# A change to a kernel

A Trainium2 kernel in raw Bass. Each change is traced through the code before it is run; then its result is given, and at the end why.

## The inputs

From the reference program:

~~~python
D_MODEL = 1024
BATCH = 1
SEQ = 512
DEPTH = 1
SSD_HEADS = 8
SSD_HEAD_DIM = 64
SSD_D = SSD_HEADS * SSD_HEAD_DIM
SSD_GROUPS = 2
SSD_STATE = 128
SSD_CONV = 4
SSD_CHUNK = 128
SSD_CONV_DIM = SSD_D + 2 * SSD_GROUPS * SSD_STATE
SSD_COLS = SSD_D + SSD_CONV_DIM + SSD_HEADS
RWKV_HEADS = 8
RWKV_HEAD_DIM = 64
RWKV_D = RWKV_HEADS * RWKV_HEAD_DIM
DECAY_LORA = 64
AAA_LORA = 64
GATE_LORA = 128
RWKV_COLS = 3 * RWKV_D + DECAY_LORA + AAA_LORA + GATE_LORA
RWKV_GN_EPS = 64e-5
D_MIX = SSD_D + RWKV_D
D_IN = SSD_COLS + RWKV_COLS
D_FF = 2816
FFN_CONV = 3
NORM_EPS = 1e-6
D_BRANCH = 512
N_BRANCHES = 3
EPS = 1e-6
GMLP_CHUNK = 128
GMLP_GROUPS = 4
GMLP_GDIM = D_BRANCH // GMLP_GROUPS
GLA_HEADS = 4
GLA_DK = D_BRANCH // 2 // GLA_HEADS
GLA_DV = D_BRANCH // GLA_HEADS
GLA_GATE_RANK = 16
GLA_GATE_TAU = 16.0
GLA_CHUNK = 64
DSA_HEADS = 4
DSA_HDIM = D_BRANCH // DSA_HEADS
DSA_IDX_HEADS = 4
DSA_IDX_DIM = 64
DSA_QBLOCK = 128
DSA_TOPK_MAX = 256
N_BUCKETS = 32
N_GROUPS = 4
def setup_inputs(seed=0):
    out = dict(first_inputs(seed))
    for name, value in second_inputs(seed + 1).items():
        if name != "x":
            out[name + "_2"] = value
    return out
def setup_inputs(seed=0):
    import zlib
    import numpy as np
    out = dict(_drawn_inputs(seed))
    spreads = {}
    factors = {'ssd_conv_b': 2.832,
     'rwkv_w2': 8.0,
     'rwkv_a0': 3.484,
     'rwkv_k_k': 3.451,
     'rwkv_ln_w': 3.072,
     'rwkv_ln_b': 6.892,
     'ffn_conv_b': 3.131,
     'b_mod_2': 4.463,
     'g_norm1_2': 3.131,
     'g_norm2_2': 3.572,
     'gmlp_ln_g_2': 8.0,
     'gmlp_ln_b_2': 27.74,
     'gmlp_b_s_2': 7.537,
     'gla_w_gate2_2': 4.394,
     'gla_b_gate_2': 8.0,
     'gla_norm_g_2': 8.0,
     'dsa_qnorm_g_2': 8.0,
     'dsa_knorm_g_2': 8.0,
     'rel_bias_2': 7.124,
     'b_branch_gate_2': 8.0,
     'b_group_2': 33.08,
     'b_router_2': 37.333}
    for name, (base, spread) in spreads.items():
        noise = np.random.default_rng([zlib.crc32(name.encode()), seed]).standard_normal(out[name].shape)
        drawn = base * np.exp(spread * noise) if base else spread * noise
        out[name] = __import__('jax').numpy.asarray(drawn.astype(out[name].dtype))
    for name, factor in factors.items():
        out[name] = (out[name] * factor).astype(out[name].dtype)
    return out
~~~

## The kernel

This version passes the check below. Parts that the changes do not touch are left out, as marked.

~~~python
from contextlib import ExitStack
import numpy as np
import concourse.bass as bass
from concourse import mybir
F32 = mybir.dt.float32
F32R = mybir.dt.float32r
I32 = mybir.dt.int32
ALU = mybir.AluOpType
ACT = mybir.ActivationFunctionType
AX = mybir.AxisListType
T = 512
P = 128
NT = T // P
# ... lines 14 to 36 left out
XS, BM, CM, DT, WA, GL, RR, KK_, VV, ZZ, N_PROJ = 0, 4, 6, 8, 9, 10, 11, 15, 19, 23, 28
# ... lines 38 to 44 left out
CONSTS, N_CONST = layout(
    [("ident", P), ("ones", P), ("blk64", P), ("flip", P), ("strict64", P), ("incl64", P), ("incl128", P),
     ("level0t", P)] + [(f"level{k}", P) for k in range(7)] +
    [("carry64", T), ("carry128", T), ("sel16", NE * P), ("bucket", 2 * T), ("neg128", P)])
SMALL, N_SMALL = layout(
    [("g_pre_mix", KT), ("g_post_mix", KT), ("g_pre_ffn", KT), ("g_post_ffn", KT),
     ("conv_w", 4 * 8), ("conv_b", 8), ("dt_bias", 1), ("a_log", 1), ("d_skip", 4), ("ssd_norm", 4),
     ("mu", 14), ("w0", 4), ("a0", 4), ("k_k", 4), ("k_a", 4), ("r_k", 4), ("ln_w", 4), ("ln_b", 4),
# ... lines 53 to 60 left out
def build(nc, units, fixed, x, skew, out):
    ctx = ExitStack()
    with ctx:
# ... lines 64 to 76 left out
        def sem(name):
            if name not in sems:
                sems[name] = ctx.enter_context(nc.semaphore(name))
            return sems[name]
        def C(name, rows=P, a=0, b=None):
            o, w = CONSTS[name]
            return fix[0:rows, C0 + o + a:C0 + o + (w if b is None else b)]
        def S(name, j=0, n=1, rows=P):
            o, _ = SMALL[name]
            return fix[0:rows, S0 + o + j:S0 + o + j + n]
# ... lines 87 to 100 left out
        def bank_of(what, k=0):
            return place[what, k][0]
        def filled(eng, what, k=0, it=None):
            b, n, per = place[what, k]
            eng.wait_ge(full[b], n + 1 if it is None else it * per + (n + 1))
        def emptied(eng, what, k=0, it=None):
            b, n, per = place[what, k]
            eng.wait_ge(free[b], n + 1 if it is None else it * per + (n + 1))
        def freed(what, k=0):
# ... lines 110 to 113 left out
            def link(self, ins):
                self.n += 1
                ins.then_inc(self.sem, 1)
                self.eng.wait_ge(self.sem, self.n if self.it is None else self.it * self.per + self.n)
# ... lines 118 to 123 left out
        def part(name, off, cols, base=None):
            return nc.alloc_sbuf_tensor_at(name, [P, cols], F32R, offset=(arena_at if base is None else base) + 4 * off)
# ... lines 126 to 144 left out
        YM = N_PROJ * PADW
        WK = YM + 8 * T
        def proj(t, r0=0, r1=P, shift=0):
# ... lines 148 to 154 left out
        w_in1 = Weights("w_in1", WK + 4096)
# ... lines 156 to 176 left out
        k_strict, k_incl, k_level0t = [C(name, b=CH) for name in ("strict64", "incl64", "level0t")]
        k_ident, k_level0, k_level5 = [C(name, a=CH) for name in ("strict64", "incl64", "level0t")]
# ... lines 179 to 260 left out
        one_ka = small(4)
# ... lines 262 to 264 left out
        sel4 = small(1)
# ... lines 266 to 281 left out
        token = small(4).bitcast(I32)
# ... lines 283 to 298 left out
        def _(pe):
            chunk = [0]
            def mm(o, l, r, start=True, stop=True):
                return nc.tensor.matmul(o, l, r, start=start, stop=stop)
            def tr(o, i):
                k = i.shape[0]
                return nc.tensor.transpose(o, i, C("ident", k, 0, k))
# ... lines 306 to 313 left out
            def take(weights, it=None, per=0):
                q = chunk[0]
                chunk[0] += 1
                pe.wait_ge(sem("split_ready"), q + 1 if it is None else it * per + (q + 1))
                return weights.slot(q)
            def norm_sum(what, srcs, ones, ready, b=4):
                o = open_(what, 0, b)
                for k, src in enumerate(srcs):
                    pe.wait_ge(*ready(k))
                    last = mm(o, ones, src, k == 0, k == len(srcs) - 1)
                close(last, what)
            n_rs = [0]
            def token_sums(what, srcs, ready, b=4):
                o = open_(what, 0, b)
                for k, src in enumerate(srcs):
                    pe.wait_ge(*ready(k))
                    for j in range(4):
                        last = mm(o[32 * j:32 * j + 32, 0:P], C("ones", P, 0, 32), src[:, j * P:(j + 1) * P],
                                  k == 0, k == len(srcs) - 1)
                close(last, what)
            def spread_rs(what, b=4):
                n_rs[0] += 1
                pe.wait_ge(sem("rstd_ready"), n_rs[0])
                o = open_(("rs", what), 0, b)
                for j in range(4):
                    last = mm(o[:, j * P:(j + 1) * P], C("ident", P, 32 * j, 32 * j + 1).to_broadcast([P, P]), v_rs[:, 0:P])
                close(last, ("rs", what))
            def tile_of(w, nk, width, col, rhs, o, first, ready=None):
                hi, lo = [part_.rearrange("p (k c) -> p k c", k=nk) for part_ in w]
                c = slice(col, col + P)
                for k in range(nk):
                    if ready:
                        pe.wait_ge(sem(ready), k + 1)
                    begun = mm(o, hi[:, k, c], rhs.hi(k), k == 0, False)
                    if first and k == 0:
                        begun.then_inc(sem("split_used"), 1)
# ... lines 350 to 357 stand in the diff
                    t0 += 1
            def modulation(i):
                if i:
                    emptied(pe, "mod_rows", i - 1)
                    if i == 1:
                        pe.wait_ge(sem("sel_ready"), 1)
                    for j in range(2):
                        c = MOD_COLS + 2 * (i - 1) + j
                        last = mm(PSB[7][:, c:c + 1], mod_rows[:, j * P:(j + 1) * P], sel4[:, :])
                    if i == N_MOD1:
                        last.then_inc(sem("mod_ready"), 1)
                        return
                rows_of_unit(i, W_MOD_UNIT + i, 7)
            def rows_of_unit(i, u, b):
                pe.wait_ge(sem(f"weights{u % RING}_loaded"), 16 * (u // RING + 1))
                w = ring[:, u % RING, :].rearrange("p (k c) -> p k c", k=KT)
                o = open_("mod_rows", i, b)
                for r in range(2):
                    for j in range(4):
                        k = 2 * j + r
                        last = mm(o[32 * j:32 * j + 32, 0:256], csil[:, k:k + 1].to_broadcast([P, 32]), w[:, k, :],
                                  r == 0, r == 1)
                close(last, "mod_rows", i)
            def last_rows(g, j):
                rows_of_unit(N_MOD1 + 2 * g + j, W_MOD2_UNITS[g] + j, 5 + j)
            def last_columns(g):
                o = open_("mod_columns", g, 7)
                for j in range(2):
                    emptied(pe, "mod_rows", N_MOD1 + 2 * g + j)
                    for c in range(2):
                        last = mm(o[:, 2 * j + c:2 * j + c + 1], mod_rows2[g][j][:, c * P:(c + 1) * P], sel4[:, :])
                close(last, "mod_columns", g)
            pe.wait_ge(sem("ident_loaded"), 16)
            pe.wait_ge(sem("x_loaded"), 16 * NT)
            for k in range(KT):
                o = open_("x", k, k % 4)
                for t in range(NT):
                    last = tr(o[:, t * P:(t + 1) * P], A(XT + t * D + k * P, P))
# ... lines 396 to 408 stand in the diff
                o = open_("xs_tm", t, t)
                for k in range(4):
                    last = tr(o[:, k * P:(k + 1) * P], proj(XS + k)[:, t * P:(t + 1) * P])
                close(last, "xs_tm", t)
            def prepare(m, step, b):
                c = slice(m * P, (m + 1) * P)
                if step == 1:
                    pe.wait_ge(sem("tanh_ready"), 1)
                    close(mm(open_("a_low", m, b), M("wa2", CH, P)[:, c], proj(WA, CH, P)), "a_low", m)
                if step == 2:
                    close(mm(open_("w_low", m, b), M("wa2", 0, CH)[:, c], A(TW, T, 0, CH)), "w_low", m)
                if step == 3:
                    pe.wait_ge(sem("sq_kk"), m + 1)
                    o = open_("kk_sums", m, b)
                    for t in range(NT):
                        last = mm(o[:, 2 * t:2 * t + 2], pr_P[:, t * P:(t + 1) * P], C("blk64")[:, 0::CH])
                    close(last, "kk_sums", m)
                if step == 4:
                    norm_sum(f"sum_bonus{m}", [pr_INV], C("blk64"), lambda _: (sem("bonus_in"), m + 1), b)
                if step == 5:
                    pe.wait_ge(sem("kk_rs_ready"), m + 1)
                    o = open_("kk_rs", m, b)
                    for t in range(NT):
                        for e in range(2):
                            last = mm(o[rows_of(e), t * P:(t + 1) * P], kk_rs[:, 2 * t + e:2 * t + e + 1].to_broadcast([P, CH]),
                                      C("ident"))
                    close(last, "kk_rs", m)
            prepare(0, 1, 4)
            for i in range(2):
                o = open_("b_tm", i, 5 + i)
                for t in range(2):
                    for g in range(2):
                        last = tr(o[:, (t * 2 + g) * P:(t * 2 + g + 1) * P],
# ... lines 442 to 459 left out
            def cs_row(h):
                close(mm(open_("cs_row", h, 5 + h % 2), C("sel16", 8, h * P, (h + 1) * P), ym(5, 0, 8)), "cs_row", h)
            o = open_("chunk_decay", 0, 7)
            for h in range(8):
                last = mm(o[:, h * NT:(h + 1) * NT], C("sel16", 8, h * P, (h + 1) * P), ym(5, 0, 8)[:, P - 1::P])
# ... lines 465 to 509 left out
            for m in range(4):
                pe.wait_ge(sem("pair_ready"), m + 1)
                o = open_("last_decay", m, 0)
                for e in range(2):
                    for i in range(2):
                        last = mm(o[rows_of(i), e * NT:(e + 1) * NT], C("ident")[:, rows_of(e)],
# ... lines 516 to 609 left out
                for e in range(2):
                    for i in range(2):
                        mm(c8(o)[rows_of(i), 4 * e:4 * e + 4, :], C("ident")[:, rows_of(e)], chunks(proj(RR + m), i), True, False)
# ... lines 613 to 640 left out
            def sum_y(m):
                emptied(pe, ("rwkv_y", 0), m)
                norm_sum(f"sum_y{m}", [ew(m)], C("blk64"),
                         lambda _: (freed(("rwkv_y", 1), m), place[("rwkv_y", 1), m][1] + 1), 4 + m % 2)
            for m in range(4):
# ... lines 646 to 650 left out
                for t in range(NT):
                    for i in range(2):
                        q, cn = rows_of(i), 2 * t + i
                        for e in range(2):
                            b = 4 * e + t
                            last = mm(c8(o[i])[rows_of(e), t, :], C("ident")[q, q], c8(proj(KK_ + m))[q, b, :], True, cn == 0)
# ... lines 657 to 668 left out
            for m in range(4):
                pe.wait_ge(sem("sq_y"), m + 1)
                for t in range(NT):
                    c = 2 * (m * NT + t)
                    last = mm(o[:, c:c + 2], proj(VV + m)[:, t * P:(t + 1) * P], C("blk64")[:, 0::CH])
            close(last, "head_squares")
            pe.wait_ge(sem("head_rs_ready"), 1)
            for m in range(4):
                o = open_("y_rs", m, m)
                for t in range(NT):
                    for e in range(2):
                        c = 2 * (m * NT + t) + e
                        last = mm(o[e * CH:(e + 1) * CH, t * P:(t + 1) * P],
                                  head_rs[:, c:c + 1].to_broadcast([P, CH]), C("ident"))
# ... lines 683 to 686 left out
            project("mix", 4, w_out1, y1, ready="y_ready")
            def sums(what, names, ready):
                token_sums(what, names, lambda k: (sem(ready), k + 1))
# ... lines 690 to 696 left out
            def up(kind, phase, sub, it=None, ready=None):
                for i in range(4):
# ... lines 699 to 701 left out
                    close(tile_of(w, KT, P, 0, in_ff, o, True, None if i else ready), kind + "_up", k)
# ... lines 703 to 711 left out
            def gated(kind, n):
# ... lines 713 to 720 left out
                chunk[0] += 12 * (times - 1)
# ... lines 722 to 725 left out
            up("ffn", "first", 0, ready="ffn_in_ready")
# ... lines 727 to 732 left out
            for i in range(2):
                close(mm(open_("bias_row", i, 6 + i)[0:4, :], S("rel_bias", 0, 4), C("bucket", P, i * T, (i + 1) * T)),
# ... lines 735 to 738 left out
            project("p2", 1, w_in2, in2, MISC, ready="h_ready")
# ... lines 740 to 742 left out
            project("p2", 4, w_in2, in2)
# ... lines 744 to 748 left out
            project("p2", 3, w_in2, in2, 8)
            norm_sum("gmlp_mean", [p2(AV + k) for k in range(4)], C("ones"), lambda k: (free[bank_of("p2", AV + k)], place["p2", AV + k][1] + 1))
            project("p2", 2, w_in2, in2, 14)
            sums("gmlp_var", [A(g_SQ + k * T) for k in range(4)], "sq_gmlp")
            project("p2", 1, w_in2, in2, 18)
            spread_rs("gmlp_var")
            project("p2", 1, w_in2, in2, 22)
# ... lines 756 to 764 left out
            for g in range(4):
                o = open_("mixed", g, 4 + g)
                for t in range(NT):
                    c = slice(t * P, (t + 1) * P)
                    mm(o[:, c], A(g_VT, 2048)[:, t * T + g * P:t * T + (g + 1) * P], A(g_WS)[:, g * P:(g + 1) * P], True, False)
                    last = mm(o[:, c], C("ones"), M("b_s")[:, g * P:(g + 1) * P], False, True)
# ... lines 771 to 835 left out
            def spread(what, i, rs):
                o = open_(what, i, 4 + i % 4)
                for j in range(4):
                    last = mm(o[:, j * P:(j + 1) * P], C("ident", P, 32 * j + i, 32 * j + i + 1).to_broadcast([P, P]), rs)
# ... lines 840 to 887 left out
            def logits(hh, t):
# ... lines 889 to 893 left out
                close(mm(o[:, 0:n], C("flip"), A(d_HK[hh] + 384 - t * P, n), False, True), ("logits", hh), t)
# ... lines 895 to 930 left out
            def statistics(k):
# ... lines 932 to 934 left out
                return mm(o_route[32:64, :], C("ones")[:, 0:32], A(SQ2 + k * T), k == 0, k == KT - 1)
# ... lines 936 to 960 left out
            mm(o[:, 0:16], C("incl128"), hot16, True, False)
            mm(o[:, 0:16], C("ones"), pre[:, 0:16], False, True)
            close(mm(o[:, 16:20], C("ones"), pre[:, 16:20]), "rank")
            for i in range(2):
                emptied(pe, "mod_columns", i)
                o = open_("gt2_row", i, 6 + i)
                for k in range(4):
                    last = mm(o[:, k * P:(k + 1) * P], mod[:, 40 + 4 * i + k:41 + 4 * i + k].to_broadcast([P, P]), C("ident"))
# ... lines 969 to 1029 left out
        def _(act):
# ... lines 1031 to 1036 left out
                f(v_rs[:, 0:P], v_tmp[:, 0:P], ACT.Sqrt).then_inc(sem("rstd_ready"), 1)
            n_x, n_hi = [0], [0]
            def squares_of_x(dst, name, term=None):
                for k in range(KT):
                    if term:
                        emptied(act, term, k)
                    else:
                        act.wait_ge(sem("x_updated"), n_x[0] + k + 1)
                    f(dst(k), res[:, k, :], ACT.Square).then_inc(sem(name), 1)
                n_x[0] += 0 if term else KT
            def round_hi(tiles, what, shift=None):
                for k in range(KT):
                    if k < KT - 1:
                        act.wait_ge(sem("scaled"), n_hi[0] + k + 1)
                    else:
                        emptied(act, ("rs", what))
                    if shift is None:
                        f(tiles.hi(k), tiles.raw(k), ACT.Copy).then_inc(sem("hi_rounded"), 1)
                    else:
                        f(tiles.hi(k), tiles.raw(k), ACT.Identity, bias=shift(k)).then_inc(sem("hi_rounded"), 1)
                n_hi[0] += KT - 1
            def evac(what, k, o, i=None, func=ACT.Copy, **kw):
                filled(act, what, k)
                f(o, PSB[bank_of(what, k)] if i is None else i, func, **kw).then_inc(freed(what, k), 1)
            act.dma_start(fix[:, 0:2 * P], fixed[:, 0:2 * P]).then_inc(sem("ident_loaded"), 16)
            act.dma_start(fix[:, S0:M0], fixed[:, S0:M0]).then_inc(sem("params_loaded"), 16)
            act.wait_ge(sem("x_loaded"), 16 * NT)
            act.dma_start(fix[:, 2 * P:S0], fixed[:, 2 * P:S0]).then_inc(sem("fixed_loaded"), 16)
            act.dma_start(fix[:, M0:N_FIX], fixed[:, M0:N_FIX]).then_inc(sem("fixed_loaded"), 16)
            for k in range(KT):
                evac("x", k, res[:, k, :])
            rstd()
            act.wait_ge(sem("params_loaded"), 16)
# ... lines 1070 to 1076 stand in the diff
                    f(proj(XS + t - 10), proj(XS + t - 10), ACT.Silu).then_inc(sem("xbc_ready"), 1)
                if t == 18:
                    f(expA[:, :], S("a_log"), ACT.Exp).then_inc(sem("exp_a_ready"), 1)
                    act.wait_ge(sem("dt_abs_ready"), 1)
                    f(ym(4, 0, 8), ym(3, 0, 8), ACT.Exp, scale=-1.0).then_inc(sem("dt_exp_ready"), 1)
                if t == 20:
                    act.wait_ge(sem("to_end_ready"), 1)
                    f(ym(3, 0, 8), ym(3, 0, 8), ACT.Exp).then_inc(sem("to_end_exp_ready"), 1)
            act.wait_ge(sem("mixed"), 2)
            f(A(TW, T, 0, CH), proj(WA, 0, CH), ACT.Tanh).then_inc(sem("tanh_ready"), 1)
            f(proj(GL), proj(GL), ACT.Sigmoid).then_inc(sem("sigmoid_ready"), 1)
            def prepare(m, step):
                if step == 1:
                    if m == 0:
                        act.wait_ge(sem("mixed"), 14)
                    f(pr_P, proj(KK_ + m), ACT.Square, scale=S("k_k", m)).then_inc(sem("sq_kk"), 1)
                    f(pr_KK, proj(KK_ + m), ACT.Copy, scale=S("k_k", m)).then_inc(sem("kk_scaled"), 1)
                    evac("a_low", m, pr_B, None, ACT.Sigmoid, bias=S("a0", m))
                    emptied(act, "a_low", m)
                    f(pr_INV, pr_B, ACT.Identity, scale=S("k_a", m), bias=one_ka[:, m:m + 1]).then_inc(sem("ka_ready"), 1)
                if step == 2:
                    evac("w_low", m, pr_W, None, ACT.Sigmoid, bias=S("w0", m))
                if step == 4:
                    act.wait_ge(sem("kk_inverted"), m + 1)
                    f(kk_rs, kk_rs, ACT.Sqrt).then_inc(sem("kk_rs_ready"), 1)
                if step == 5:
                    act.wait_ge(sem("log_sums_ready"), m + 1)
                    filled(act, f"sum_bonus{m}")
                    f(pr_INV, pr_P, ACT.Exp, scale=EXP_HALF).then_inc(sem("exp_pair"), 1)
                    f(pr_P, pr_P, ACT.Exp, scale=-EXP_HALF).then_inc(sem("exp_pair"), 1)
            prepare(0, 1)
            for i in range(2):
                evac("b_tm", i, A(s_BT + i * T))
# ... lines 1110 to 1273 left out
            def gate(n, m):
# ... lines 1275 to 1282 left out
                evac(("gates", n), m, sig[n][m % b], None, ACT.Sigmoid, bias=S("b_branch", n * KT + m))
# ... lines 1284 to 1353 left out
        def _(dve):
# ... lines 1355 to 1360 left out
            def ts(o, a, s1, s2=None, op0=ALU.mult, op1=None):
                return V.tensor_scalar(o, a, s1, s2, op0) if op1 is None else V.tensor_scalar(o, a, s1, s2, op0, op1)
# ... lines 1363 to 1375 left out
            def scaled_parts(tiles, what, rs, gain, ready, shift=None):
                for k in range(KT + 2):
                    if k < KT:
                        stt(tiles.raw(k), res[:, k, :], gain(k), rs, ALU.mult, ALU.mult)\
                            .then_inc(sem("scaled") if k < KT - 1 else freed(("rs", what)), 1)
                    if k >= 2:
                        j = k - 2
                        dve.wait_ge(sem("hi_rounded"), n_hi[0] + j + 1)
                        raw, hi = tiles.raw(j), tiles.hi(j).bitcast(F32)
                        if shift is None:
                            tt(tiles.lo(j), raw, hi, ALU.subtract).then_inc(sem(ready), 1)
                        else:
                            stt(tiles.lo(j), raw, shift(j), hi, ALU.add, ALU.subtract).then_inc(sem(ready), 1)
                n_hi[0] += KT
            def split(tiles, k, ready):
                link(V.tensor_copy(tiles.hi(k), tiles.raw(k)))
                tt(tiles.lo(k), tiles.raw(k), tiles.hi(k).bitcast(F32), ALU.subtract).then_inc(sem(ready), 1)
            def log1p(o, u, t1, t2):
                link(ts(t1, u, 2.0, None, ALU.add))
                link(V.reciprocal(t1, t1))
                link(tt(t1, t1, u, ALU.mult))
                link(tt(t2, t1, t1, ALU.mult))
                link(ts(o, t2, 1.0 / (2 * LOG1P_TERMS + 1)))
                for i in range(LOG1P_TERMS - 1, 0, -1):
                    link(stt(o, o, 1.0 / (2 * i + 1), t2, ALU.add, ALU.mult))
                link(stt(o, o, 1.0, t1, ALU.add, ALU.mult))
            for k in range(KT):
                emptied(dve, "x", k)
                tt(A(SQ + k * T), res[:, k, :], res[:, k, :], ALU.mult).then_inc(sem("sq_pre_mix"), 1)
            pv = A(PROJ, N_PROJ * PADW).rearrange("p (t c) -> p t c", c=PADW)
            V.memset(pv[:, :, 0:3], 0.0).then_inc(sem("pads_zeroed"), 1)
            dve.wait_ge(sem("params_loaded"), 16)
            rs = rstd("sum_pre_mix", 1.0 / D, 1e-6)
            scaled_parts(in1, "sum_pre_mix", rs, lambda k: S("g_pre_mix", k), "xn_ready")
            dve.wait_ge(sem("fixed_loaded"), 32)
# ... lines 1411 to 1416 stand in the diff
                link(ts(buf, proj(t), S("conv_w", 3 * 8 + t), S("conv_b", t), ALU.mult, ALU.add))
                link(stt(buf, proj(t, shift=1), S("conv_w", 2 * 8 + t), buf, ALU.mult, ALU.add))
                link(stt(buf, proj(t, shift=2), S("conv_w", 1 * 8 + t), buf, ALU.mult, ALU.add))
                link(stt(buf, proj(t, shift=3), S("conv_w", t), buf, ALU.mult, ALU.add))
                V.tensor_copy(proj(t), buf).then_inc(sem("conv_ready"), 1)
            dt, cs, de, t3, t4, t5, t6, t7 = [ym(i, 0, 8) for i in (0, 5, 2, 3, 4, 1, 6, 7)]
            emptied(dve, "proj", DT)
            link(ts(dt, proj(DT, 0, 8), S("dt_bias", rows=8), None, ALU.add))
            link(ts(t3, dt, -1.0))
            tt(t3, t3, dt, ALU.max).then_inc(sem("dt_abs_ready"), 1)
            for i, t in enumerate([WA, GL] + list(range(RR, RR + 12))):
                emptied(dve, "proj", t)
                buf = A(CONV + 2 * T + (i % 2) * T)
                link(tt(buf, proj(t, shift=1), proj(t), ALU.subtract))
                stt(proj(t), buf, S("mu", i), proj(t), ALU.mult, ALU.add).then_inc(sem("mixed"), 1)
                if i == 5:
                    dve.wait_ge(sem("dt_exp_ready"), 1)
                    log1p(t5, t4, t6, t7)
                    link(ts(dt, dt, 0.0, None, ALU.max))
                    link(stt(dt, t5, 2.0, dt, ALU.mult, ALU.add))
                    link(ts(t6, dt, expA[0:8, :], -1.0, ALU.mult, ALU.mult))
                    link(V.tensor_tensor_scan(cs, C("carry128", 8), t6, 0.0, ALU.mult, ALU.add))
                    last = four(cs)[:, :, P - 1:P].to_broadcast([8, NT, P])
                    tt(four(t3), last, four(cs), ALU.subtract).then_inc(sem("to_end_ready"), 1)
                if i == 8:
                    dve.wait_ge(sem("to_end_exp_ready"), 1)
                    tt(de, t3, dt, ALU.mult).then_inc(sem("dt_ready"), 1)
            def prepare(m, step):
                kt, rt, vt = proj(KK_ + m), proj(RR + m), proj(VV + m)
                if step == 2:
                    dve.wait_ge(sem("ka_ready"), m + 1)
                    link(tt(kt, kt, pr_INV, ALU.mult))
                    stt(pr_INV, rt, S("r_k", m), kt, ALU.mult, ALU.mult).then_inc(sem("bonus_in"), 1)
                if step == 3:
                    filled(dve, "kk_sums", m)
                    ts(kk_rs, PSB[bank_of("kk_sums", m)][:, 0:8], 1e-24, None, ALU.max).then_inc(freed("kk_sums", m), 1)
                    emptied(dve, "kk_sums", m)
                    V.reciprocal(kk_rs, kk_rs).then_inc(sem("kk_inverted"), 1)
                if step == 7 or m and step == 3:
                    emptied(dve, "w_low", m)
                    V.tensor_tensor_scan(pr_P, C("carry64"), pr_W, 0.0, ALU.mult, ALU.add).then_inc(sem("log_sums_ready"), 1)
                if step == 4:
                    filled(dve, f"sum_bonus{m}")
                    tt(ym(4 + m), vt, PSB[bank_of(f"sum_bonus{m}")], ALU.mult).then_inc(freed(f"sum_bonus{m}"), 1)
                if step == 5:
                    filled(dve, "kk_rs", m)
                    dve.wait_ge(sem("kk_scaled"), m + 1)
                    tt(pr_KK, pr_KK, PSB[bank_of("kk_rs", m)], ALU.mult).then_inc(freed("kk_rs", m), 1)
                    emptied(dve, "kk_rs", m)
                    link(tt(pr_B, pr_B, pr_KK, ALU.mult))
# ... lines 1467 to 1474 stand in the diff
            d3 = dec3[:, :].rearrange("p (i t h) -> p i t h", i=3, t=NT)
            def per_head(i, t):
                return d3[:, i, t, :].unsqueeze(2).to_broadcast([P, 8, CH])
            for t in range(NT):
                filled(dve, "xs_tm", t)
                src = PSB[bank_of("xs_tm", t)].rearrange("p (h c) -> p h c", h=8)
                tt(A(s_XS2 + t * T).rearrange("p (h c) -> p h c", h=8), src, per_head(2, t), ALU.mult)\
                    .then_inc(sem("xs2_ready"), 1)
                tt(A(s_XD + t * T).rearrange("p (h c) -> p h c", h=8), src, per_head(0, t), ALU.mult)\
                    .then_inc(freed("xs_tm", t), 1)
            for g in range(2):
                filled(dve, "scores", g)
                tt(four(A(s_GT + g * T)), four(PSB[bank_of("scores", g)]), rep4(C("incl128")), ALU.mult)\
                    .then_inc(freed("scores", g), 1)
            prepare(0, 3)
            emptied(dve, "chunk_decay")
            cl = c_last[:, :].rearrange("p (h t) -> p h t", h=8)
            for t in range(3):
                filled(dve, "state", t)
                o = A(s_SI + t * T)
                if t == 0:
                    V.tensor_copy(o, PSB[bank_of("state", t)]).then_inc(freed("state", t), 1)
                else:
                    v8 = lambda a: a.rearrange("p (h c) -> p h c", h=8)
                    emptied(dve, "state", t - 1)
                    link(tt(v8(o), v8(A(s_SI + (t - 1) * T)), cl[:, :, t:t + 1].to_broadcast([P, 8, CH]), ALU.mult))
                    tt(o, o, PSB[bank_of("state", t)], ALU.add).then_inc(freed("state", t), 1)
            emptied(dve, "state", 2)
            def head_free(h):
                if h % 2 == 0:
                    dve.wait_ge(sem("ssd_head_used"), h // 2 + 1)
                else:
                    filled(dve, "ssd_y", h // 2)
            def log_decays(h):
# ... lines 1509 to 1512 left out
                for t in range(NT):
                    c = slice(t * P, (t + 1) * P)
                    last = ts(A(s_HB + (h % 4) * T)[:, c], row[:, c], d3[:, 1, t, h:h + 1], 0.0, ALU.subtract, ALU.min)
                last.then_inc(freed("cs_row", h), 1)
            def gated(m):
                filled(dve, "ssd_y", m)
                emptied(dve, "proj", ZZ + m)
                stt(ym(m), proj(XS + m), S("d_skip", m), PSB[bank_of("ssd_y", m)], ALU.mult, ALU.add)\
# ... lines 1521 to 1528 left out
            def ssd_norm(g):
                rs = PSB[bank_of(("rs", f"sum_ssd{g}"))]
                filled(dve, ("rs", f"sum_ssd{g}"))
                for i in range(2):
                    m = 2 * g + i
                    stt(ym(m), ym(m), S("ssd_norm", m), rs, ALU.mult, ALU.mult)\
# ... lines 1535 to 1552 left out
            def begin_pair(m):
# ... lines 1554 to 1560 left out
                link(ts(ew(e_AT)[:, 0:T:CH], pr_KK[:, 0:T:CH], -1.0))
# ... lines 1562 to 1630 left out
            tt(mod[:, 0:40], PSB[7][:, MOD_COLS:MOD_COLS + 40], S("b_mod", 0, 40), ALU.add).then_inc(sem("mod_added"), 1)
            dve.wait_ge(sem("mod_added"), 1)
            link(stt(gm2, mod[:, 32:40], 1.0, S("g2", 0, KT), ALU.add, ALU.mult))
# ... lines 1634 to 1641 left out
            ts(head_rs, PSB[bank_of("head_squares")][:, 0:32], 1.0 / CH, 64e-5, ALU.mult, ALU.add).then_inc(freed("head_squares"), 1)
            emptied(dve, "head_squares")
            V.reciprocal(head_rs, head_rs).then_inc(sem("head_inverted"), 1)
            for m in range(4):
                y = ew(m)
                filled(dve, "y_rs", m)
                stt(y, y, S("ln_w", m), PSB[bank_of("y_rs", m)], ALU.mult, ALU.mult).then_inc(freed("y_rs", m), 1)
                emptied(dve, "y_rs", m)
                emptied(dve, f"sum_bonus{m}")
                link(stt(y, y, S("ln_b", m), ym(4 + m), ALU.add, ALU.add))
# ... lines 1652 to 1659 left out
            def add_normed(src, gain, what, rs):
                for k in range(KT + 1):
                    if k < KT:
                        stt(src(k), src(k), S(gain, k), rs, ALU.mult, ALU.mult)\
# ... lines 1664 to 1680 left out
            def last_mod(g):
                c = slice(40 + 4 * g, 44 + 4 * g)
                filled(dve, "mod_columns", g)
                tt(mod[:, c], PSB[7][:, 0:4], S("b_mod", 40 + 4 * g, 4), ALU.add).then_inc(freed("mod_columns", g), 1)
            rs = rstd("sum_pre_ffn", 1.0 / D, 1e-6)
            scaled_parts(in_ff, "sum_pre_ffn", rs, lambda k: S("g_pre_ffn", k), "ffn_in_ready")
            def conv_gate(j, phase, sub, it=None):
# ... lines 1688 to 1693 left out
                for i in range(4):
                    emptied(dve, "ffn_up", (phase, sub, i), it)
                    u, c = lambda s_: A(F_UB + i * PADW + 3 - s_), A(F_CB + i * T)
                    link(ts(c, u(0), tap(i, 2), tap(i, 3), ALU.mult, ALU.add))
# ... lines 1698 to 1731 left out
            link(stt(gmod[:, :], mod[:, 8:8 + KT], 1.0, S("g1", 0, KT), ALU.add, ALU.mult))
# ... lines 1733 to 1737 left out
            for m in range(2):
                filled(dve, "forget", m)
                ts(bt[m], PSB[bank_of("forget", m)], S("b_gate", m), None, ALU.add).then_inc(freed("forget", m), 1)
                emptied(dve, "forget", m)
                link(ts(et[m], bt[m], -1.0))
                tt(et[m], et[m], bt[m], ALU.min).then_inc(sem("forget_abs"), 1)
            for m in range(2):
                dve.wait_ge(sem("forget_exp"), m + 1)
                log1p(qk[0], et[m], qk[1], A(l_AT))
                link(ts(bt[m], bt[m], -1.0, 0.0, ALU.mult, ALU.max))
                link(stt(bt[m], qk[0], 2.0, bt[m], ALU.mult, ALU.add))
                link(ts(et[m], bt[m], -1.0 / 16))
                link(V.tensor_tensor_scan(bt[m], C("carry128"), et[m], 0.0, ALU.mult, ALU.add))
            last_mod(1)
            filled(dve, "w_s")
            tt(four(A(g_WS)), four(PSB[bank_of("w_s")]), rep4(C("incl128")), ALU.mult).then_inc(freed("w_s"), 1)
# ... lines 1754 to 1763 left out
            for k in range(4):
                v = p2(AV + k)
                last = stt(v, v, S("gmlp_g", k), rs, ALU.mult, ALU.mult)
# ... lines 1767 to 1771 left out
                ts(v, v, S("gmlp_b", k), None, ALU.add).then_inc(sem("gmlp_v_ready"), 1)
            for m in range(2):
                emptied(dve, "p2", GQ + m)
                ts(p2(GQ + m), p2(GQ + m), 0.125).then_inc(sem("level_ready"), 1)
            dve.wait_ge(sem("level_ready"), 2)
            def merge_level(lv):
                mask = C("ident" if lv == 0 else f"level{lv - 1}").bitcast(mybir.dt.int32)
# ... lines 1779 to 1812 left out
            def invert_rows(what, rs):
                filled(dve, what)
                ts(rs, PSB[bank_of(what)][:, 0:P], 1.0 / P, 1e-6, ALU.mult, ALU.add).then_inc(freed(what), 1)
# ... lines 1816 to 1840 left out
            link(ts(qg[:, :], S("q_g"), float(P) ** -0.5))
            for i in range(8):
                t = p2(DQ + i)
                filled(dve, "qk_rs", i)
                stt(t, t, qg[:, :] if i < 4 else S("k_g"), PSB[bank_of("qk_rs", i)], ALU.mult, ALU.mult)\
                    .then_inc(freed("qk_rs", i), 1)
            for hh in range(4):
# ... lines 1848 to 1850 left out
                stt(o, o, S("gla_g"), PSB[bank_of("gla_rs", hh)], ALU.mult, ALU.mult)\
# ... lines 1852 to 1871 left out
            link(V.tensor_copy(ma[0], C("neg128")))
            emptied(dve, "iw")
            for t in range(1, NT):
                n = (t + 1) * P
                for hh in range(4):
# ... lines 1877 to 1879 left out
                    if hh == 0:
                        ts(sc[t], r_, w_).then_inc(sem("relu_used"), 1)
# ... lines 1882 to 1884 left out
                link(tt(sc[t][:, t * P:n], sc[t][:, t * P:n], C("neg128"), ALU.add))
# ... lines 1886 to 1896 left out
            for t in range(1, NT):
                dve.wait_ge(topk, 6 * 15 + 3 + t)
                link(ts(ma[t], sc[t], -3e38, -1e30, ALU.is_gt, ALU.mult))
            def masked(i):
# ... lines 1901 to 1908 left out
                V.tensor_reduce(nmax[:, i % 4:i % 4 + 1], lg, AX.X, ALU.max, negate=True).then_inc(sem("logits_ready"), 1)
# ... lines 1910 to 1914 left out
            for i in range(16):
# ... lines 1916 to 1921 left out
                ts(lg, lg, rinv[:, t:t + 1]).then_inc(sem("probs_ready"), 1)
# ... lines 1923 to 1935 left out
            for k in range(KT):
                last = ts(g_route[:, k, 0:20], M("w_route")[:, k * 20:(k + 1) * 20], gm2[:, k:k + 1])
            last.then_inc(sem("g_route_ready"), 1)
            filled(dve, "c_route")
            tt(c_route, PSB[bank_of("c_route")][:, 0:20], S("b_route", 0, 20), ALU.add).then_inc(freed("c_route"), 1)
# ... lines 1941 to 1948 left out
            link(V.tensor_copy(x_rows[:, :, D + 4:D + 5].bitcast(I32), token.unsqueeze(2)))
# ... lines 1950 to 1953 left out
            link(ts(rs4.unsqueeze(2), rows[:, :, 32:33], 1.0 / D, 1e-6, ALU.mult, ALU.add))
# ... lines 1955 to 1965 left out
            def first_of(hot, below):
                link(stt(hot, below, 0.0, first, ALU.is_equal, ALU.mult))
                link(V.tensor_reduce(none, hot, AX.X, ALU.max))
                link(tt(hot, hot, each(none), ALU.is_equal))
            link(V.tensor_reduce(mx, lg[:, :, 0:4], AX.X, ALU.max))
# ... lines 1971 to 1973 left out
            link(V.tensor_reduce(none, oh, AX.X, ALU.max))
# ... lines 1975 to 1985 left out
            link(V.tensor_reduce(sel, rt_p.rearrange("p (t g c) -> p t c g", t=NT, g=4), AX.X, ALU.add))
            link(V.tensor_reduce(v1, sel, AX.X, ALU.max))
# ... lines 1988 to 1990 left out
            link(V.tensor_reduce(v2, sel, AX.X, ALU.max))
# ... lines 1992 to 2001 left out
            link(ts(ov, count, 128.0, None, ALU.is_gt))
# ... lines 2003 to 2008 left out
            link(ts(delta, delta, 384.0, None, ALU.add))
# ... lines 2010 to 2013 left out
            link(V.tensor_reduce(rank, grid, AX.X, ALU.add))
            for t in range(NT):
                ts(hot[t], slot_ids, rank[:, t:t + 1], rs4[:, t:t + 1], ALU.is_equal, ALU.mult).then_inc(sem("hot_ready"), 1)
            link(V.tensor_copy(slot, rank))
            dve.wait_ge(sem("route_exp"), 1)
            link(V.tensor_reduce(pg, rt_e.rearrange("p (t c) -> p t c", t=NT), AX.X, ALU.add))
            dve.wait_ge(sem("route_exp"), 2)
            link(ts(w1, ev, 1.0, None, ALU.add))
# ... lines 2022 to 2033 left out
            def scale_of(b):
                dve.wait_ge(sem(f"rows{b % 3}_loaded"), 16 * (b // 3 + 1))
                ts(x_scale[b % 2], C("ident"), xb[b % 3][:, D + 5:D + 6]).then_inc(sem("scale_ready"), 1)
            def split_rows(b):
                for i in range(2):
                    filled(dve, "rows", 2 * b + i)
                    for k in range(4 * i, 4 * i + 4):
                        last = ts(xt_raw[xt_of(b)][:, k * P:(k + 1) * P], PSB[4 + i][:, k % 4 * P:(k % 4 + 1) * P],
# ... lines 2042 to 2058 left out
                    else:
                        last.then_inc(sem("rows_out"), 1)
            expert_lo(0)
            split_rows(0)
            g3 = gid_m.rearrange("p (j c) -> p j c", c=3)
            link(tt(g3, oc[:, 1:4].unsqueeze(1).to_broadcast([P, 3, 3]), jc.unsqueeze(2).to_broadcast([P, 3, 3]), ALU.is_le))
            link(V.tensor_reduce(gid, g3, AX.X, ALU.add))
            link(ts(gid_f[:, 0:3], gid, 12.0))
            link(stt(gid_f[:, 3:6], gid, 0.0, gid_f[:, 0:3], ALU.is_equal, ALU.add))
            link(ts(gid_f[:, 6:9], gid, 3.0, -2.0, ALU.is_equal, ALU.mult))
            link(tt(gid_f[:, 6:9], gid_f[:, 6:9], gid_f[:, 0:3], ALU.add))
            V.tensor_copy(gid_i, gid_f).then_inc(sem("groups_ready"), 1)
            expert_lo(1)
            dve.wait_ge(sem("rows0_loaded"), 16)
            for s in range(NX):
                b, i = s // 4, s % 4
                filled(dve, "expert_up", s)
                dve.wait_ge(sem("expert_silu"), s + 1)
                stt(e_act[s % 2], PSB[bank_of("expert_up", s)][:, 256:512], xb[b % 3][:, D + i:D + i + 1], e_sg[s % 2],
                    ALU.mult, ALU.mult).then_inc(freed("expert_up", s), 1)
                if s + 2 < NX:
                    expert_lo(s + 2)
                if i == 0 and b:
                    add_rows(b - 1)
                if i == 0 and b + 1 < NB:
                    scale_of(b + 1)
                if i == 2 and b + 1 < NB:
                    split_rows(b + 1)
            add_rows(NB - 1)
        @block.gpsimd
        def _(pool):
            ch = Chain(pool, "pool_step")
            unit, chunk = [0], [0]
# ... lines 2092 to 2101 stand in the diff
                    hi, lo = weights.slot(q + c)
                    if it is not None:
                        pool.sem_inc(sem("chunk_waited"), 1)
# ... lines 2105 to 2111 stand in the diff
                with pool.Fori(0, times) as it:
                    ch.enter(it, 4)
                    split_unit(weights, 1, it)
# ... lines 2115 to 2128 stand in the diff
            filled(pool, "mix", KT - 1)
            split_units(w_ff, 3 * NF, 2)
            filled(pool, "ffn_down", ("last", 0, KT - 1))
            split_units(w_in2, 18, 2)
            filled(pool, "p2", 35)
            split_units(w_br[0], 2 * 6)
            filled(pool, "dsa_y", 3)
            split_units(w_br[2], 6 + 4)
            filled(pool, "mix2", KT - 1)
            nc.gpsimd.iota(slot_ids_i, [[1, P]], base=0, channel_multiplier=0).then_inc(sem("slot_ids_made"), 1)
            pool.wait_ge(sem("slots_ready"), 1)
            for j in range(8):
                emptied(pool, "x_rows", j)
            pool.wait_ge(sem("slots_emptied"), 16 * NB)
            for t in range(NT):
                nc.gpsimd.indirect_dma_start(slots[:, :], bass.IndirectOffsetOnAxis(ap=slot[:, t:t + 1], axis=0),
                                             x_rows[:, t, :], None).then_inc(sem("rows_placed"), 16)
            for b in range(NB):
                pool.wait_ge(sem("rows_out"), b + 1)
                nc.gpsimd.indirect_dma_start(
                    out[:, :], bass.IndirectOffsetOnAxis(ap=xb[b % 3][:, D + 4:D + 5].bitcast(I32), axis=0),
                    xb[b % 3][:, 0:D], None, bounds_check=T - 1, oob_is_err=False).then_inc(sem(f"out{b % 3}_stored"), 16)
            for i in range(3):
                pool.wait_ge(sem(f"out{i}_stored"), 16 * ((NB - i + 2) // 3))
        @block.sync
        def _(sp):
            for t in range(NT):
                sp.dma_start(A(XT + t * D, D), x[t * P:(t + 1) * P, :]).then_inc(sem("x_loaded"), 16)
            for u in range(RING):
                sp.dma_start(ring[:, u, :], units[u, :, :]).then_inc(sem(f"weights{u}_loaded"), 16)
            end1 = W_MOD_UNIT + N_MOD1
            mods = dict([(W_MOD_UNIT + i, i) for i in range(N_MOD1)] +
                        [(W_MOD2_UNITS[g] + j, N_MOD1 + 2 * g + j) for g in range(2) for j in range(2)])
# ... lines 2162 to 2171 left out
            def load_unit(u):
# ... lines 2173 to 2175 left out
                else:
                    sp.wait_ge(sem("split_ready"), halves_split(before))
                sp.dma_start(ring[:, u % RING, :], units[place_of(u), :, :]).then_inc(sem(f"weights{u % RING}_loaded"), 16)
            def stream(first, end):
                times = (end - first) // RING
                with sp.Fori(0, times) as i:
                    for j in range(RING):
                        u = first + j
                        sp.wait_ge(sem("split_ready"), i * (2 * RING) + halves_split(u - RING))
                        sp.dma_start(ring[:, u % RING, :],
                                     units[bass.ds(RING * i + place_of(u), 1), :, :].rearrange("a p n -> (a p) n"))\
                            .then_inc(sem(f"weights{u % RING}_loaded"), 16)
# ... lines 2188 to 2257 left out
def _constants():
    f = np.float32
    s, t = np.arange(P)[:, None], np.arange(P)[None, :]
    out = {"ident": s == t, "ones": np.ones((P, P)), "blk64": s // CH == t // CH, "flip": s + t == P - 1,
# ... lines 2262 to 2277 left out
def _prepare(i):
# ... lines 2279 to 2312 left out
    small = {
# ... lines 2314 to 2317 left out
        "k_a": i["rwkv_k_a"], "r_k": i["rwkv_r_k"], "ln_w": i["rwkv_ln_w"], "ln_b": i["rwkv_ln_b"],
# ... lines 2319 to 2348 left out
~~~

## The check

Each version is built for the chip and then run in the instruction-level simulator with its race detector on. The run must end, and the outputs must be finite and agree with the reference within bounds. A version can fail by a data race, a semaphore race, a deadlock, NaN or inf, wrong values, a read of memory that it has not written, or a refusal by the build. The simulator fills memory that was never written with NaN and refuses most reads of bytes that still belong to an earlier tile.

## Change 1, to the kernel above

~~~diff
--- before.py
+++ after.py
@@ -350,8 +350,8 @@
                     mm(o, lo[:, k, c], rhs.hi(k), False, False)
                     last = mm(o, hi[:, k, c], rhs.lo(k), False, k == nk - 1)
                 return last
-            def project(what, n_units, weights, rhs, t0=0, b0=0, nb=4, ready=None):
-                for i in range(2 * n_units):
+            def project(what, n_units, weights, rhs, t0=0, b0=0, nb=4, ready=None, left_out=0):
+                for i in range(2 * n_units - left_out):
                     w = take(weights)
                     o = open_(what, t0, b0 + t0 % nb)
                     close(tile_of(w, KT, P, 0, rhs, o, True, None if i else ready), what, t0)
@@ -396,13 +396,16 @@
                 close(last, "x", k)
             token_sums("sum_pre_mix", [A(SQ + k * T) for k in range(KT)], lambda k: (sem("sq_pre_mix"), k + 1))
             spread_rs("sum_pre_mix")
-            project("proj", 14, w_in1, in1, ready="xn_ready")
+            project("proj", 14, w_in1, in1, ready="xn_ready", left_out=1)
+            chunk[0] += 1
             pe.wait_ge(sem("fixed_loaded"), 32)
             pe.wait_ge(sem("dt_ready"), 1)
             o = open_("dec3", 0, 4)
             for i in range(3):
                 for t in range(NT):
                     last = tr(o[:, (i * NT + t) * 8:(i * NT + t + 1) * 8], ym([0, 5, 2][i], 0, 8)[:, t * P:(t + 1) * P])
+                    if i == 0 and t == 0:
+                        last.then_inc(sem("split_used"), 1)
             close(last, "dec3")
             pe.wait_ge(sem("xbc_ready"), 8)
             for t in range(NT):
@@ -1070,7 +1073,7 @@
             round_hi(in1, "sum_pre_mix")
             f(csil[:, :], S("c", 0, KT), ACT.Silu).then_inc(sem("csil_ready"), 1)
             act.wait_ge(sem("pads_zeroed"), 1)
-            for t in range(N_PROJ):
+            for t in range(N_PROJ - 1):
                 evac("proj", t, proj(t), None, ACT.Silu if ZZ <= t < ZZ + 4 else ACT.Copy)
                 if 10 <= t < 18:
                     act.wait_ge(sem("conv_ready"), t - 9)
@@ -1411,6 +1414,8 @@
             for name, o in [("strict64", k_strict), ("incl64", k_incl), ("level0t", k_level0t), ("ident", k_ident)] + \
                     [(f"level{i}", k_level[i]) for i in range(6)]:
                 link(tt(o, C(name, b=CH), C(name, a=CH), ALU.add))
+            V.tensor_reduce(sel4[:, :], C("ident")[:, 0::32], AX.X, ALU.add).then_inc(sem("sel_ready"), 1)
+            link(ts(one_ka[:, :], S("k_a", 0, 4), -1.0, 1.0, ALU.mult, ALU.add))
             for t in range(8):
                 emptied(dve, "proj", t)
                 buf = A(CONV + (t % 2) * T)
@@ -1467,8 +1472,6 @@
                 if step == 6:
                     dve.wait_ge(sem("exp_pair"), 2 * m + 2)
                     link(tt(rt, rt, pr_P, ALU.mult))
-            V.tensor_reduce(sel4[:, :], C("ident")[:, 0::32], AX.X, ALU.add).then_inc(sem("sel_ready"), 1)
-            link(ts(one_ka[:, :], S("k_a", 0, 4), -1.0, 1.0, ALU.mult, ALU.add))
             filled(dve, "dec3")
             V.tensor_copy(dec3[:, :], PSB[bank_of("dec3")][:, 0:96]).then_inc(freed("dec3"), 1)
             emptied(dve, "dec3")
@@ -2092,10 +2095,10 @@
             def unit_loaded(u, it=None, per=0):
                 v = 16 * (u // RING + 1)
                 pool.wait_ge(sem(f"weights{u % RING}_loaded"), v if it is None else it * (16 * per // RING) + v)
-            def split_unit(weights, i, it=None):
+            def split_unit(weights, i, it=None, halves=2):
                 u, q = unit[0] + i, chunk[0] + 2 * i
                 unit_loaded(u, it, 2)
-                for c in range(2):
+                for c in range(halves):
                     if i:
                         pool.wait_ge(sem("split_used"), q + c if it is None else it * 4 + (q + c))
                     raw = ring[:, u % RING, c * CHUNK:(c + 1) * CHUNK]
@@ -2105,7 +2108,7 @@
                     first = nc.gpsimd.tensor_scalar(hi, raw, 1.0, 1.0, ALU.mult, ALU.mult)
                     ch.link(first)
                     nc.gpsimd.tensor_tensor(lo, raw, hi.bitcast(F32), ALU.subtract).then_inc(sem("split_ready"), 1)
-            def split_units(weights, n, between=0):
+            def split_units(weights, n, between=0, last=2):
                 split_unit(weights, 0)
                 unit[0] += between
                 times = (n - 1) // 2
@@ -2115,14 +2118,15 @@
                     split_unit(weights, 2, it)
                 ch.leave(times)
                 if n % 2 == 0:
-                    split_unit(weights, n - 1)
+                    split_unit(weights, n - 1, None, last)
                 unit[0] += n
                 chunk[0] += 2 * n
-            nc.gpsimd.iota(token, [[P, NT]], base=0, channel_multiplier=1)
             nc.gpsimd.iota(ids_i[:, 0:4], [[P, 4]], base=0, channel_multiplier=0).then_inc(sem("ids_ready"), 1)
             nc.gpsimd.iota(ids_i[:, 4:7], [[1, 3]], base=0, channel_multiplier=0).then_inc(sem("ids_ready"), 1)
             nc.gpsimd.iota(ids_i[:, 7:11], [[-1, 4]], base=4, channel_multiplier=0).then_inc(sem("ids_ready"), 1)
-            split_units(w_in1, 14)
+            split_units(w_in1, 14, last=1)
+            pool.wait_ge(sem("split_ready"), 2 * 14 - 1)
+            nc.gpsimd.iota(token, [[P, NT]], base=0, channel_multiplier=1).then_inc(sem("split_ready"), 1)
             unit[0] += N_MOD1
             filled(pool, "ry_w", 3)
             split_units(w_out1, 4)
~~~

### Trace

1. Hunks in order.
 - `project` gains `left_out`, so it runs `2 * n_units - left_out` trips.
 - PE: the "proj" call runs 27 trips instead of 28, `chunk[0] += 1` follows, and the first dec3 transpose increments `split_used`.
 - ACT: the evacuation loop runs `range(N_PROJ - 1)`.
 - DVE: the reduce into `sel4` (with `sel_ready`) and the linked write of `one_ka` move from before dec3 to before the convolutions.
 - Pool: `split_unit` takes `halves`, `split_units` takes `last`. The `token` iota moves after the w_in1 split, behind a wait for `split_ready` 27, and now increments `split_ready`.

2. Which tile disappears? `XS, BM, CM, DT, WA, GL, RR, KK_, VV, ZZ, N_PROJ = 0, 4, 6, 8, 9, 10, 11, 15, 19, 23, 28`. ZZ owns 23 to 26, since ACT tests `ZZ <= t < ZZ + 4` and DVE uses `ZZ + m` for m below 4. Tile 27 has no name. The column count agrees: 4+2+2+1+1+1+4+4+4+4 = 27. No printed line names `proj(27)`: the mix list ends at `RR + 11` = 22, and the convolutions stop at 7. The DVE memset still zeroes its pad. Whether a left-out line names "proj" 27 cannot be seen.

3. PSUM banks. Trip t0 opens bank `t0 % 4`; tile 27 would have taken bank 3. Its fill on PE and its free on ACT vanish together. Bank 3 then goes from tile 23 to `open_("xs_tm", t, t)` at t = 3. The counts come from `place`, read through `b, n, per = place[what, k]`; the body of `open_` is left out. A fill and a free removed as a pair leave neither count ahead of the other if `place` is recorded where `open_` runs. ACT still performs tile 23's evacuation, so bank 3 is released.

4. `split_ready` by hand. Unit 0 gives chunks 0 and 1, count 2. The loop has `times = (14 - 1) // 2` = 6 trips of two units, four chunks each: first trip ends at 6, the fourth at 18, the sixth at 26. The tail call has n = 14, even, so `split_unit(weights, 13, None, 1)` does c = 0 only: chunk 26, count 27. Then `pool.wait_ge(sem("split_ready"), 2 * 14 - 1)` is 27, which is reachable, and the iota makes 28. `chunk[0] += 2 * n` gives 28 on Pool. On PE, 27 takes plus 1 give 28. The next take waits for 29, met by chunk 28's subtract. The two sides agree.

5. Could the iota's increment stand in for another? Two increments could meet a wait for 27 if the iota overtook chunk 26's subtract. The Trainium skill (GPSIMD Engine Reference) warns that consecutive Pool instructions are no barrier between cores. The explicit wait for 27 closes that: the iota starts only after all 27 increments have landed. On the other side, chunk 28's subtract follows `filled(pool, "ry_w", 3)` and `ch.link(first)`. `ry_w` is filled by PE, whose earlier takes go only up to 27, so these takes do not themselves prove the iota done. Between them stand the first tensor_scalar of chunk 28 and its completion wait, the same Pool queue carrying both; the skill calls the GpSimd queue strict FIFO per core, and an instruction completes only when all eight cores are done. Each core finishes the iota before its share of the tensor_scalar, so that completion implies the iota's work is done on every core. Closed by `ch.link(first)`.

6. SP waits. A reload of unit 13's ring slot waits `halves_split(before)`; its body is left out, but `i * (2 * RING)` shows two counts per unit, so unit 13 asks for at most 28. The iota supplies 28 without any PE progress beyond `split_used` 26. The overwritten raw half c = 0 was read by chunk 26, complete at 27; half c = 1 has no reader. No cycle and no early overwrite.

7. `split_used`. Chunk 26 waits for 26, produced by the first matmuls of chunks 0 to 25. PE makes 27 in the project loop; the transpose with `i == 0 and t == 0` makes 28. The next Pool wait is for w_out1 unit 1: q = 28 + 2 = 30, met by 28 plus the begins of chunks 28 and 29. Without the transpose it would be one short. Does anything need 28 before dec3? dec3 sits behind `dt_ready`, which needs DVE i == 8 and ACT t == 20; Pool meanwhile has passed its last w_in1 wait at 26. No circle. All increments are on PE, where the skill (TensorE) states that matmuls complete in program order. The last transpose is i = 2, t = 3, so `close` increments a different instruction.

8. Does dropping ACT's last evacuation loosen a reuse of in1 or of the weight slots? Tile 26's evacuation waits for the close of chunk 26, the last matmul to read in1 or a w_in1 slot. With chunk 27 gone, tile 26 proves as much as tile 27 proved. `TW` is written after it on ACT, behind `mixed` 2.

9. Moved DVE lines. Sources: `C("ident")` is already read by the mask loop directly above, after `fixed_loaded` 32; ident itself is ordered through PE's `ident_loaded` wait and `emptied(dve, "x", k)`. `S("k_a")` lies in S0:M0, covered by `params_loaded`. Destinations `sel4` and `one_ka` are separate `small` buffers, and neither line reads the other's result.

10. Does ACT still read `one_ka` after its write? ACT's `prepare(0, 1)` waits `mixed` 14. DVE passes the link of `one_ka` before the first convolution, hence before any `mixed` increment. Ordered directly now. `sel4` is guarded by `pe.wait_ge(sem("sel_ready"), 1)` with its increment on the reduce itself; earlier production only helps.

11. `token`. The reader is DVE's copy into `x_rows` in routing. PE takes chunk 28 only at `split_ready` 29, which includes the iota, and DVE's routing waits on PE results far later. So the write precedes the read. The three `ids_ready` iotas keep their increments and no longer have `token` in front of them.

12. Weighing. No count is off by one: 28 on `split_ready`, 28 on `split_used`, 28 on both chunk counters. The riskiest new access is the iota with its borrowed `split_ready` increment, closed by the wait for 27 before it and the link after it. The remaining doubt is a left-out line naming tile 27 or a stricter view of mixed increments. The forecast is a pass.

Verdict before the run: it passes the check (chance of passing: 87 in 100).

### Result

The version passed the check. It also gave the right result on a Trainium2 chip.

## Why change 1 passed

A near version failed with a semaphore race:

~~~text
SemaphoreRace: PE (I-861) waits for semaphore $120 split_ready >= 27, which can be met by Pool (I-13632) (incremented it to 27) and also by Pool (I-13633) (incremented it to 28): on hardware the wait may pass after either.
~~~

From that version to this one:

~~~diff
--- before.py
+++ after.py
@@ -2122,10 +2122,10 @@
                 unit[0] += n
                 chunk[0] += 2 * n
-            nc.gpsimd.iota(token, [[P, NT]], base=0, channel_multiplier=1)
             nc.gpsimd.iota(ids_i[:, 0:4], [[P, 4]], base=0, channel_multiplier=0).then_inc(sem("ids_ready"), 1)
             nc.gpsimd.iota(ids_i[:, 4:7], [[1, 3]], base=0, channel_multiplier=0).then_inc(sem("ids_ready"), 1)
             nc.gpsimd.iota(ids_i[:, 7:11], [[-1, 4]], base=4, channel_multiplier=0).then_inc(sem("ids_ready"), 1)
             split_units(w_in1, 14, last=1)
-            pool.sem_inc(sem("split_ready"), 1)
+            pool.wait_ge(sem("split_ready"), 2 * 14 - 1)
+            nc.gpsimd.iota(token, [[P, NT]], base=0, channel_multiplier=1).then_inc(sem("split_ready"), 1)
             unit[0] += N_MOD1
             filled(pool, "ry_w", 3)
~~~

The easiest place to break is the borrowed 28th increment of `split_ready`. Chunk 27 is gone, but later counts still assume 28. After unit 0 (2), six loop trips (26) and the halved last unit, the subtract of chunk 26 makes 27. PE's `take` for chunk 26 waits for 27 before it reads that slot.

In the near version `pool.sem_inc(sem("split_ready"), 1)` stood directly behind that subtract. The message names I-13632 (to 27) and I-13633 (to 28) as both able to meet PE's wait for 27; they are likely the subtract and the `sem_inc`. The Trainium skill (PSUM) says a sequencer instruction waits only for earlier ones to be dispatched, so such an increment can fire with the subtract in flight, and PE could read `lo` unfinished. That harm was not run.

Here `pool.wait_ge(sem("split_ready"), 2 * 14 - 1)` holds the extra increment back until the subtract has completed, so only the subtract can meet 27. The iota carries the 28th on its own completion. Chunk 28's subtract follows `ch.link(first)`, whose tensor_scalar stands behind the iota on Pool, so the 29th stays separate.

The deciding rule, that for a `>=` wait an increment which the wait does not count, but which can be counted in place of one that it does, must be ordered after that wait or after the increments that it counts, fits the message.

The trace in hindsight. The forecast was right. Step 5 decided it: it asked whether a second increment could meet the wait for 27 and closed it with the new Pool wait, which is what the near version lacked. The recount holds: 2, then 26 after six trips, 27, 28; both chunk counters 28; the next `split_used` wait 30; 27 named tiles. Step 3 rested on the unseen `open_` and `place`, step 6 on the unseen `halves_split`, and step 2 left open an unseen reader of tile 27. The pass settles those three doubts for the simulator run, and the chip's right result agrees.

To carry over. When a dropped piece of work is replaced by a bare increment to keep a semaphore's count, check that the increment is ordered after the completion of the one before it, or after the wait that counts that one; otherwise a sequencer increment behind an engine instruction can be counted in its place.
